# A change to a kernel

A Trainium2 kernel in Tile. Each change is traced through the code before it is run; then its result is given, and at the end why.

## The inputs

From the reference program:

~~~python
D_MODEL = 1024
BATCH = 1
SEQ = 2048
DEPTH = 1
DEC_BATCH = 1
DEC_SEQ = 32
PAST_LEN = 512
CHUNK = 64
D_MIX = D_MODEL
W_GROUP = D_MIX // 4
POOL_WINDOWS = (2, 4, 8, 16)
N_POOL_GROUPS = len(POOL_WINDOWS)
POOL_GC = W_GROUP // N_POOL_GROUPS
POOL_HIST = max(POOL_WINDOWS) - 1
CONF_K = 31
SCONV_K = 3
MLP_CHUNK = 128
MLP_HEADS = 4
MLP_HD = W_GROUP // MLP_HEADS
D_IN = 8 * W_GROUP
D_FF = ((-(-8 * D_MODEL // 3) + 255) // 256) * 256
EPS = 1e-6
kernel_name = "hybrid_streaming_encoder_step"
_drawn_inputs = setup_inputs
def setup_inputs(seed: int = 0) -> dict:
    key = jax.random.key(seed)
    ks = jax.random.split(key, 24)
    nrm = lambda k, s, sc: jax.random.normal(k, s, jnp.float32) * sc
    return {
        "x_prompt": nrm(ks[0], (BATCH, SEQ, D_MODEL), 1.0),
        "x_sample": nrm(ks[1], (DEC_BATCH, DEC_SEQ, D_MODEL), 1.0),
        "state_pool": nrm(ks[2], (DEPTH, DEC_BATCH, POOL_HIST, W_GROUP), 1.0),
        "state_conv": nrm(ks[3], (DEPTH, DEC_BATCH, CONF_K - 1, W_GROUP), 0.5),
        "state_short_conv": nrm(ks[4], (DEPTH, DEC_BATCH, SCONV_K - 1, W_GROUP), 0.5),
        "g_mix": 1.0 + nrm(ks[5], (DEPTH, D_MODEL), 0.1),
        "w_in": nrm(ks[6], (DEPTH, D_MODEL, D_IN), D_MODEL ** -0.5),
        "w_pool": nrm(ks[7], (DEPTH, N_POOL_GROUPS, POOL_GC, POOL_GC), POOL_GC ** -0.5),
        "pool_scale": 1.0 + nrm(ks[8], (DEPTH, W_GROUP), 0.1),
        "w_conf_dw": nrm(ks[9], (DEPTH, CONF_K, W_GROUP), CONF_K ** -0.5),
        "b_conf_dw": nrm(ks[10], (DEPTH, W_GROUP), 0.02),
        "conf_ln_g": 1.0 + nrm(ks[11], (DEPTH, W_GROUP), 0.1),
        "conf_ln_b": nrm(ks[12], (DEPTH, W_GROUP), 0.02),
        "w_sconv": nrm(ks[13], (DEPTH, SCONV_K, W_GROUP), SCONV_K ** -0.5),
        "w_s": nrm(ks[14], (DEPTH, MLP_HEADS, MLP_CHUNK, MLP_CHUNK), MLP_CHUNK ** -0.5),
        "b_s": 1.0 + nrm(ks[15], (DEPTH, MLP_HEADS, MLP_CHUNK), 0.1),
        "w_out": nrm(ks[16], (DEPTH, D_MIX, D_MODEL), D_MIX ** -0.5),
        "g_ffn": 1.0 + nrm(ks[17], (DEPTH, D_MODEL), 0.1),
        "w_gate": nrm(ks[18], (DEPTH, D_MODEL, D_FF), D_MODEL ** -0.5),
        "w_up": nrm(ks[19], (DEPTH, D_MODEL, D_FF), D_MODEL ** -0.5),
        "w_down": nrm(ks[20], (DEPTH, D_FF, D_MODEL), D_FF ** -0.5),
        "g_final": 1.0 + nrm(ks[21], (D_MODEL,), 0.1),
    }
def setup_inputs(seed=0):
    import zlib
    import numpy as np
    out = dict(_drawn_inputs(seed))
    spreads = {}
    factors = {'b_conf_dw': 5.712, 'conf_ln_b': 8.0}
    for name, (base, spread) in spreads.items():
        noise = np.random.default_rng([zlib.crc32(name.encode()), seed]).standard_normal(out[name].shape)
        drawn = base * np.exp(spread * noise) if base else spread * noise
        out[name] = __import__('jax').numpy.asarray(drawn.astype(out[name].dtype))
    for name, factor in factors.items():
        out[name] = (out[name] * factor).astype(out[name].dtype)
    return out
~~~

## The kernel

This version passes the check below. Parts that the changes do not touch are left out, as marked.

~~~python
# ... lines 1 to 3 stand in the diff
from concourse import mybir
from concourse._compat import with_exitstack
F32 = mybir.dt.float32
F32R = mybir.dt.float32r
AF = mybir.ActivationFunctionType
ALU = mybir.AluOpType
P = 128
D = 1024
KT = D // P
T_PROMPT = 2048
T_SAMPLE = 32
T = T_PROMPT + T_SAMPLE
C = 416
NCH = T // C
TB = 104
NTB = C // TB
NIN = 16
# ... lines 21 to 33 stand in the diff
_o = 0
for _n, _w in (
    ("g_mix", 8), ("g_ffn", 8), ("g_final", 8), ("pool_scale", 2), ("b_conf", 2),
    ("ln_g", 2), ("ln_b", 2), ("w_conf", 62), ("w_sconv", 6), ("rc", 30),
):
# ... lines 39 to 41 left out
def tail(p):
    lo, hi = PASSES[p][0] * C, (PASSES[p][-1] + 1) * C
    if hi <= T_PROMPT:
        return hi - lo, 0
    return T_PROMPT - lo, hi - T_PROMPT
def pieces(p, h):
    n0, n1 = tail(p)
    out = []
    for src, dst, n in ((h, 0, n0), (h + n0 + h, n0, n1)):
        while n:
            m = min(n, C - dst % C)
            out.append((src, dst, m))
            src, dst, n = src + m, dst + m, n - m
    return out
def width(p, h):
    n0, n1 = tail(p)
    return h + n0 + (h + n1 if n1 else 0)
@with_exitstack
def trunk_kernel(ctx: ExitStack, tc: tile.TileContext, a):
    nc = tc.nc
    PSUM = bass.MemoryType.PSUM
    ctx.enter_context(tc.manual_schedule(engines=MANUAL))
# ... lines 64 to 74 stand in the diff
        return par[:, OFF[name] + i : OFF[name] + i + 1]
    ident = const.tile([P, P], F32, name="ident")
    nc.gpsimd.memset(ident, 0.0)
    nc.gpsimd.affine_select(
        out=ident, in_=ident, compare_op=ALU.not_equal, fill=1.0, base=0,
        pattern=[[-1, P]], channel_multiplier=1,
    )
    ones = const.tile([P, P], F32, name="ones")
    nc.gpsimd.memset(ones, 1.0)
    mhalf = const.tile([P, NTB], F32, name="mhalf")
    nc.vector.memset(mhalf, -0.5)
    idle = ps_ax.tile([P, 512], F32, tag="ax", name="idle")
    for _ in range(8):
        nc.tensor.matmul(idle[:, :P], ones, ones, start=True, stop=True)
    warm = const.tile([P, NTB], F32, name="warm")
    nc.scalar.activation(out=warm, in_=mhalf, func=AF.Square)
    def row(name):
        return rowp.tile([P, C], F32, tag="row", name=name, bufs=6)
    def weight(pool, src, lo_eng, cuts=1, between=None, raw=None):
        hi = pool.tile([P, KT, P], F32R, tag="whi", name="whi")
        lo = pool.tile([P, KT, P], F32R, tag="wlo", name="wlo")
        hf, lf = (t.rearrange("p k m -> p (k m)") for t in (hi, lo))
        if raw is None:
            raw = wts.tile([P, D], F32, tag="raw", name="raw", bufs=2)
        n = D // cuts
        for q in range(cuts):
            o = slice(q * n, (q + 1) * n)
            nc.sync.dma_start(out=raw[:, o], in_=src[:, o])
            nc.scalar.copy(out=hf[:, o], in_=raw[:, o])
            lo_eng.tensor_sub(out=lf[:, o], in0=raw[:, o], in1=hf[:, o].bitcast(F32))
            if between:
                between(q)
        return hi, lo
    def sum_tok(ssum):
        tok = ps_ax.tile([P, 512], F32, tag="ax", name="tok")
# ... lines 110 to 114 left out
    def rsqrt_of(toks, scale, n=NTB, rt=None):
        ms = rowp.tile([P, NTB], F32, tag="ms", name="ms")
        w = n // len(toks)
        for j, tok in enumerate(toks):
            nc.vector.tensor_scalar(
                out=ms[:TB, j * w : (j + 1) * w], in0=tok, scalar1=scale, scalar2=EPS,
                op0=ALU.mult, op1=ALU.add,
            )
        if rt is None:
            rt = rowp.tile([P, NTB], F32, tag="rt", name="rt", bufs=6)
        nc.gpsimd.tensor_tensor(out=rt[:TB, :n], in0=ms[:TB, :n], in1=mhalf[:TB, :n], op=ALU.pow)
        return rt
    def diagonal(rt, n=NTB):
        dg = row("dg")
        nc.vector.tensor_mul(
            out=dg[:TB, : n * TB].rearrange("p (j n) -> p j n", j=n),
            in0=ident[:TB, :TB].rearrange("p (j n) -> p j n", j=1).broadcast_to([TB, n, TB]),
            in1=rt[:TB, :n].rearrange("p (j n) -> p j n", n=1).broadcast_to([TB, n, TB]),
        )
        return dg
    def spread(rt, n=NTB, dg=None):
        dg = diagonal(rt, n) if dg is None else dg
        rb = ps_ax.tile([P, 512], F32, tag="ax", name="rb")
        nc.tensor.matmul(rb[:, : n * TB], ones[:TB], dg[:TB, : n * TB], start=True, stop=True)
        return rb
    def spread_far(rt):
        line = dramp.tile([NTB, TB], F32, tag="line", name="line")
        nc.sync.dma_start(out=line.rearrange("j q -> q j"), in_=rt[:TB])
        r = row("rs")
        nc.sync.dma_start(out=r, in_=line.rearrange("(o j) q -> o (j q)", o=1).broadcast_to([P, C]))
        return r
    def squares(x, add_eng, acc, cost=0.55):
        for k in range(KT):
# ... lines 148 to 150 left out
            else:
                sq = row("sq")
# ... lines 153 to 155 left out
    def scaled_parts(x, gname, r, hi, lo, lo_eng, cost=0.9):
        late = None
        def rest(k, f):
            lo_eng(k).tensor_sub(out=lo[:, k], in0=f, in1=hi[:, k].bitcast(F32))
        for k in range(KT):
            f = row("f")
            nc.vector.scalar_tensor_tensor(
                out=f, in0=x(k), scalar=col(gname, k), in1=r[:, :C], op0=ALU.mult, op1=ALU.mult
            )
            nc.scalar.copy(out=hi[:, k], in_=f)
            if late:
                rest(*late)
            late = k, f
            yield cost
        rest(*late)
    def shared(k):
        return nc.gpsimd if k % 3 == 2 else nc.vector
    def product(out, w, x, beside=None, start=True, stop=True):
        n = len(x)
        for k, (whi, wlo, xhi, xlo) in enumerate(x_w(w, x)):
            if beside:
                beside(k)
            nc.tensor.matmul(out, whi, xhi, start=start and k == 0, stop=False)
            nc.tensor.matmul(out, wlo, xhi, start=False, stop=False)
            nc.tensor.matmul(out, whi, xlo, start=False, stop=stop and k == n - 1)
    def x_w(w, x):
        for (whi, wlo), (xhi, xlo) in zip(w, x):
            yield whi, wlo, xhi, xlo
    def ktiles(pair):
# ... lines 185 to 191 stand in the diff
    ahead = []
    spare = []
    active = [3]
    WAIT, LATE, DONE = object(), object(), object()
    debt = [0.0]
    def fill(budget):
        budget -= debt[0]
        late = []
        i = 0
        while budget > 0 and i < min(active[0], len(ahead)):
            step = next(ahead[i], DONE)
            if step is DONE:
                ahead.pop(i)
            elif step is WAIT or step is LATE:
                if step is LATE:
                    late.append(ahead[i])
                i += 1
            else:
                budget -= step
        while budget > 0 and spare:
            step = next(spare[0], DONE)
            if step is DONE:
                spare.pop(0)
            elif step is WAIT:
                break
            else:
                budget -= step
        for g in late:
            while (step := next(g, DONE)) is not WAIT:
                if step is DONE:
                    ahead.remove(g)
                    break
                budget -= step
        debt[0] = max(-budget, 0.0)
    made = {}
    def need(*names):
        for name in names:
            for _ in made[name]:
                pass
    def start(name, gen, spot=None):
        made[name] = gen
        ahead.insert(len(ahead) if spot is None else spot, gen)
    mh = {}
    def mixed_parts(c):
        hi = hlp.tile([P, KT, C], F32R, tag="hl", name="mhi")
        lo = hlp.tile([P, KT, C], F32R, tag="hl", name="mlo")
        late = None
        def rest(k):
            nc.vector.tensor_sub(
                out=lo[:, k : k + 2], in0=mix[c][:, k : k + 2], in1=hi[:, k : k + 2].bitcast(F32)
            )
        mh[c] = ktiles((hi, lo))
        for k in (4, 6, 0, 2):
            nc.scalar.copy(out=hi[:, k : k + 2], in_=mix[c][:, k : k + 2])
            if late is not None:
                rest(late)
            late = k
            yield 0.9
# ... lines 250 to 263 stand in the diff
        for m0 in range(0, KT, 2):
            w = {m: ktiles(weight(wts, a["w_out"][m], nc.gpsimd)) for m in (m0, m0 + 1)}
            for c in chunks:
                need(("mixed", c))
                for m in w:
                    ps = ps_mm.tile([P, 512], F32, tag="mm", name="ps")
                    product(ps[:, :C], [w[m][k] for k in order], [mh[c][k] for k in order])
                    if (c, m) in then:
                        then[c, m]()
                    fill(3.7)
# ... lines 274 to 281 stand in the diff
        def load_mixer_consts():
            nc.sync.dma_start(out=wpool, in_=a["wpool"])
            nc.sync.dma_start(out=wst, in_=a["wst"])
            nc.sync.dma_start(out=bsb, in_=a["bsb"])
            nc.gpsimd.affine_select(
                out=wst, in_=wst, compare_op=ALU.is_ge, fill=0.0, base=0,
                pattern=[[0, 4], [1, P]], channel_multiplier=-1,
            )
        rfirst = mconst.tile([P, C], F32, name="rfirst")
        def first_h():
            xr = bigp.tile([P, KT, C], F32, tag="big", name="xr")
            hi = hlp.tile([P, KT, C], F32R, tag="hl", name="hi")
            lo = hlp.tile([P, KT, C], F32R, tag="hl", name="lo")
            w = {}
            for m in (14, 15):
                w[m] = [wts.tile([P, KT, P], F32R, tag=t, name=t) for t in ("whi", "wlo")]
                w[m].append(wts.tile([P, D], F32, tag="raw", name="raw", bufs=2))
            def split(m, q, lo_eng):
                whi, wlo, raw = w[m]
                o, k = slice(2 * q * P, 2 * (q + 1) * P), slice(2 * q, 2 * q + 2)
                nc.sync.dma_start(out=raw[:, o], in_=a["w_in"][m][:, o])
                nc.scalar.copy(out=whi[:, k], in_=raw[:, o].rearrange("p (k m) -> p k m", k=2))
                lo_eng.tensor_sub(
                    out=wlo[:, k], in0=raw[:, o].rearrange("p (k m) -> p k m", k=2), in1=whi[:, k].bitcast(F32)
                )
# ... lines 307 to 334 left out
        def halo(buf, name, h, p):
            n0, n1 = tail(p)
# ... lines 337 to 342 left out
        def keep(buf, name, h, p):
            if p + 1 < len(PASSES):
                n0, _ = tail(p)
                prev[name] = segp.tile([P, 2, h], F32, tag="keep_" + name, name="keep")
                nc.gpsimd.tensor_copy(out=prev[name], in_=buf[:, :, n0 : n0 + h])
        def states(buf, name, h, p):
            keep(buf, name, h, p)
            n0, n1 = tail(p)
# ... lines 351 to 368 left out
                        ps = ps_mm.tile([P, 512], F32, tag="mm", name="ps")
# ... lines 370 to 374 left out
        def in_v(p, products):
            chunks = PASSES[p]
            n0, n1 = tail(p)
# ... lines 378 to 387 left out
                mix[c] = bigp.tile([P, KT, C], F32, tag="big", name="mix")
# ... lines 389 to 466 left out
        def in_gates(p, h, then=()):
# ... lines 468 to 486 left out
                tp = ps_ax.tile([P, 512], F32, tag="ax", name="tp")
# ... lines 488 to 495 left out
                mx = ps_ax.tile([P, 2, 2, P], F32, tag="ax", name="mx")
# ... lines 497 to 530 left out
        def pooling(p, pz):
            late = None
            def multiply(c, t, cuts, lo, sa):
                ps = ps_ax.tile([P, 512], F32, tag="ax", name="pp")
# ... lines 535 to 539 left out
            for c in PASSES[p]:
                cuts = conv_pieces(p, 15, c)
                lo = cuts[0][0] - 15
# ... lines 543 to 545 left out
                    sa = segp.tile([P, 30 + C], F32, tag="sum", name="sa", bufs=2)
# ... lines 547 to 594 left out
        def normed_silu(p, c, cv):
# ... lines 596 to 601 left out
            total = ps_ax.tile([P, 512], F32, tag="ax", name="total")
# ... lines 603 to 619 left out
            tok = sum_tok(q0)
            yield LATE
            rt = rsqrt_of([tok], 1.0 / 256.0)
            yield WAIT
            rb = spread_far(rt)
# ... lines 625 to 637 left out
        rt = {}
        def stats(c):
            rt[c] = rowp.tile([P, NTB], F32, tag="rt", name="rt", bufs=6)
            for js in ((0, 1, 2), (3,)):
                xt = bigp.tile([P, KT * C], F32, tag="big", name="xt")
# ... lines 643 to 650 left out
        def normed(c):
            need(("stats", c))
            r = spread_far(rt[c])
            yield WAIT
            yield WAIT
            hi = hlp.tile([P, KT, C], F32R, tag="hl", name="hi")
            lo = hlp.tile([P, KT, C], F32R, tag="hl", name="lo")
            h[c] = ktiles((hi, lo))
            yield from scaled_parts(rows_from_dram(c), "g_mix", r, hi, lo, shared, 1.0)
        w, h[0] = first_h()
        raw = bigp.tile([P, KT * C], F32, tag="big", name="raw")
        w[4] = ktiles(weight(wts, a["w_in"][4], nc.vector, 2, raw=raw[:, :D]))
        w[2] = ktiles(weight(wts, a["w_in"][2], nc.vector, 2, raw=raw[:, D : 2 * D]))
        for _ in stats(0):
            pass
        pre = {}
        for ms in ((14, 15), (4,), (2,)):
            for m in ms:
                pre[0, m] = ps_mm.tile([P, 512], F32, tag="mm", name="ps")
# ... lines 670 to 674 left out
        dg = diagonal(rt[0])
        w[5] = ktiles(weight(wts, a["w_in"][5], nc.vector, 2))
        load_mixer_consts()
        rb = spread(rt[0], NTB, dg)
        nc.scalar.copy(out=rfirst, in_=rb[:, :C])
        in_v(0, project(0, h, 14, 15, w=w, pre=pre))
        start(("stats", 1), stats(1))
        start(("h", 1), normed(1))
# ... lines 683 to 686 left out
        in_gates(0, h, {(0, 12): lambda: start(("h", 2), normed(2), 0)})
# ... lines 688 to 693 left out
        need(("pooling", 0), ("normed", 0), ("stats", 3), ("stats", 4))
        in_gates(1, h, {
            (1, 13): lambda: (start(("mixed", 0), mixed_parts(0), 0), start(("h", 3), normed(3), 0)),
        })
        for _ in w_out_pass(0, {(0, 5): lambda: start(("h", 4), normed(4), 0)}):
            pass
        in_v(2, project(2, h, 14, 15))
# ... lines 701 to 707 stand in the diff
            (4, 13): lambda: start(("mixed", 2), mixed_parts(2), 0),
        })
        for i, _ in enumerate(w_out_pass(1, {
            (1, 7): lambda: start(("mixed", 3), mixed_parts(3), 0),
            (2, 7): lambda: start(("mixed", 4), mixed_parts(4), 0),
# ... lines 713 to 937 stand in the diff
    "o_v": (P, 2, T_SAMPLE),
}
def kernel(**inputs):
    import numpy as np
    import concourse.bacc as bacc
    from concourse.bass_utils import run_bass_kernel_spmd
    i = {k: np.asarray(v) for k, v in inputs.items()}
    def rows(v, n):
        return v.reshape(n, P).T
    def taps(w):
        return w.reshape(w.shape[0], 2, P).transpose(2, 1, 0).reshape(P, -1)
    def hist(s):
        return np.ascontiguousarray(s[0, 0].reshape(s.shape[2], 2, P).transpose(2, 1, 0))
    def units(w):
        return np.ascontiguousarray(w.reshape(KT, P, -1, P).transpose(2, 1, 0, 3).reshape(-1, P, D))
# ... lines 953 to 956 left out
    par = np.concatenate(
        [
            rows(i["g_mix"][0], 8), rows(i["g_ffn"][0], 8), rows(i["g_final"], 8),
            rows(i["pool_scale"][0], 2), rows(i["b_conf_dw"][0], 2), rows(i["conf_ln_g"][0], 2),
            rows(i["conf_ln_b"][0], 2), taps(i["w_conf_dw"][0]), taps(i["w_sconv"][0]), rc.reshape(P, 30),
# ... lines 962 to 969 left out
    ins = {
        "x": x.reshape(NCH, C, KT, P).transpose(0, 3, 2, 1),
        "xt": x.reshape(NCH, NTB, TB, D),
# ... lines 973 to 975 left out
        "w_gate": units(i["w_gate"][0]),
        "w_up": units(i["w_up"][0]),
        "w_down": i["w_down"][0].reshape(NFB, P, D),
        "wpool": wpool,
        "wst": i["w_s"][0].transpose(2, 0, 1),
        "bsb": np.repeat(i["b_s"][0].reshape(2, 2, P), 64, axis=1).transpose(1, 0, 2),
# ... lines 982 to 988 left out
        v = np.ascontiguousarray(v)
        arrays["in_" + name] = v
        aps[name] = nc.dram_tensor("in_" + name, v.shape, F32, kind="ExternalInput").ap()
    for name, shape in OUTS.items():
        aps[name] = nc.dram_tensor("out_" + name, shape, F32, kind="ExternalOutput").ap()
# ... lines 994 to 1000 stand in the diff
    return (
        y[:T_PROMPT][None].copy(), y[T_PROMPT:][None].copy(),
        state("o_pool", 0), state("o_pool", 1),
        state("o_conv", 0), state("o_conv", 1),
        state("o_short", 0), state("o_short", 1),
        r["out_o_v"].transpose(2, 1, 0).reshape(1, 1, T_SAMPLE, 256).copy(),
    )
~~~

## The check

Each version is built for the chip and then run in the instruction-level simulator with its race detector on. The run must end, and the outputs must be finite and agree with the reference within bounds. A version can fail by a data race, a semaphore race, a deadlock, NaN or inf, wrong values, a read of memory that it has not written, or a refusal by the build. The simulator fills memory that was never written with NaN and refuses most reads of bytes that still belong to an earlier tile. Tile gives a tile its slot at its first write; tiles of one tag take their slots in the order in which the code first writes them, while other ready work may be reordered; a deadlock over slots is found when the kernel is built. The race detector takes semaphore waits and drains, with what follows from them, as order. Queue order serves between TensorE's matmuls and transposes, except in the row-tile case below; on another engine it does not order a compute instruction's write after an earlier compute instruction's read, whatever the distance. It also counts as data races, when nothing orders them, two engines on one PSUM bank and 32-partition quadrant, reads included; two matmuls from different row tiles of one tiling mode into one bank and quadrant; and two Pool instructions in which different Q7 cores both read or both write the same 16 partitions, the cores being counted from each operand's start partition. A wait on an engine's compute instruction covers its earlier compute instructions. Most reads of SBUF or PSUM bytes last written under another tensor's name are refused, padding included.

## Change 1, to the kernel above

~~~diff
--- before.py
+++ after.py
@@ -1,3 +1,4 @@
+import itertools
 from contextlib import ExitStack
 import concourse.bass as bass
 import concourse.tile as tile
@@ -21,13 +22,19 @@
 DFF = 2816
 NFB = DFF // P
 EPS = 1e-6
-EARLY = 4
-LAST = 2
-CLOSE = 3
-STEPS = (5, 7)
+FCH = (348, 348, 346, 346, 346, 346)
+FO = tuple(sum(FCH[:i]) for i in range(len(FCH)))
+FN = 348
+FTB = 116
+FNB = FN // FTB
+FPASSES = ((0, 1), (2, 3), (4, 5))
+NG = NFB // 2
+H = KT // 2
+ORDER = ("p1", "p5", "p7", "p6", "p2", "p3", "p4")
+DOWNS = (1, 1, 2, 1, 1, 2, 1, 1, 2, 1, 1, 2, 0, 0)
+LEAD = 3
 MANUAL = {mybir.EngineType.DVE, mybir.EngineType.PE}
 PASSES = ((0,), (1, 2), (3, 4))
-FFN_PASSES = ((0, 1, 2), (3, 4))
 HV = 96
 WINDOWS = (2, 4, 8, 16)
 OFF = {}
@@ -64,11 +71,12 @@
     const = ctx.enter_context(tc.tile_pool(name="const", bufs=1))
     bigp = ctx.enter_context(tc.tile_pool(name="bigp", bufs=NCH))
     rowp = ctx.enter_context(tc.tile_pool(name="rowp", bufs=2))
-    hlp = ctx.enter_context(tc.tile_pool(name="hlp", bufs=4))
-    wts = ctx.enter_context(tc.tile_pool(name="wts", bufs=3))
     dramp = ctx.enter_context(tc.tile_pool(name="dramp", bufs=2, space=bass.MemoryType.DRAM))
     ps_mm = ctx.enter_context(tc.tile_pool(name="ps_mm", bufs=5, space=PSUM))
     ps_ax = ctx.enter_context(tc.tile_pool(name="ps_ax", bufs=3, space=PSUM))
+    mixers = ExitStack()
+    hlp = mixers.enter_context(tc.tile_pool(name="hlp", bufs=4))
+    wts = mixers.enter_context(tc.tile_pool(name="wts", bufs=3))
     par = const.tile([P, NPAR], F32, name="par")
     nc.sync.dma_start(out=par, in_=a["par"])
     def col(name, i):
@@ -185,7 +193,6 @@
         hi, lo = pair
         return [(hi[:, k], lo[:, k]) for k in range(KT)]
     x2 = {}
-    rt2 = {}
     mix = {}
     def rows_of(c):
         return lambda k: x2[c][:, k]
@@ -250,14 +257,18 @@
         rest(late)
         x2[c] = bigp.tile([P, KT, C], F32, tag="big", name="x2")
         nc.sync.dma_start(out=x2[c], in_=a["x"][c])
+    x2d = dramp.tile([P, KT, T], F32, tag="x2d", name="x2d", bufs=1)
+    rline = dramp.tile([NCH * NTB, TB], F32, tag="rline", name="rline", bufs=1)
     def ffn_stats(c, add_eng=lambda k: nc.vector):
+        nc.sync.dma_start(out=x2d[:, :, c * C : (c + 1) * C], in_=x2[c])
         acc = row("ssum")
         yield from squares(lambda k: x2[c][:, k], add_eng, acc)
         yield WAIT
         tok = sum_tok(acc)
         yield LATE
-        rt2[c] = rsqrt_of([tok], 1.0 / D)
+        rt2 = rsqrt_of([tok], 1.0 / D)
         yield WAIT
+        nc.sync.dma_start(out=rline[c * NTB : (c + 1) * NTB].rearrange("j q -> q j"), in_=rt2[:TB])
     def w_out_pass(p, then=()):
         chunks = PASSES[p]
         order = (4, 5, 6, 7, 0, 1, 2, 3)
@@ -274,8 +285,8 @@
                     nc.vector.tensor_add(out=x2[c][:, m], in0=ps[:, :C], in1=x2[c][:, m])
             yield
     with ExitStack() as st:
-        mconst = st.enter_context(tc.tile_pool(name="mconst", bufs=1))
-        segp = st.enter_context(tc.tile_pool(name="segp", bufs=1))
+        mconst = st.enter_context(tc.tile_pool(name="mconst", bufs=1, side="right"))
+        segp = st.enter_context(tc.tile_pool(name="segp", bufs=1, side="right"))
         wpool = mconst.tile([P, 2, P], F32, name="wpool")
         wst = mconst.tile([P, 4, P], F32, name="wst")
         bsb = mconst.tile([P, 2, P], F32, name="bsb")
@@ -701,7 +712,7 @@
         in_pool(2, h)
         in_glu(2, h)
         in_short(2, h)
-        ahead.append(ffn_stats(0))
+        start(("fstats", 0), ffn_stats(0))
         need(("pooling", 1), ("normed", 1), ("normed", 2))
         in_gates(2, h, {
             (3, 13): lambda: start(("mixed", 1), mixed_parts(1), 0),
@@ -713,225 +724,383 @@
         })):
             if i == 2:
                 need(("taps", 2), ("normed", 3), ("normed", 4), ("pooling", 2))
-    f2 = ctx.enter_context(tc.tile_pool(name="f2", bufs=2))
-    dwts = ctx.enter_context(tc.tile_pool(name="dwts", bufs=1))
-    hidp = ctx.enter_context(tc.tile_pool(name="hidp", bufs=6))
+    f2 = ctx.enter_context(tc.tile_pool(name="f2", bufs=3, side="right", reuse_waits="tile"))
+    rows2 = ctx.enter_context(tc.tile_pool(name="rows2", bufs=10, side="right", reuse_waits="tile"))
+    def rowf(name):
+        return rows2.tile([P, FN], F32, tag="rowf", name=name)
     f = {}
-    def f_of(c):
-        pool = f2 if c in (0, 3) else hlp
-        r = spread_far(rt2[c])
+    places = {}
+    HOLD = object()
+    def parts(name):
+        pool, tag = {"p1": (f2, "f2"), "p5": (f2, "f2"), "p7": (f2, "f2"), "p3": (places.get("f3"), "f3")}.get(
+            name, (bigp, "big")
+        )
+        t = pool.tile([P, 2, H, FN], F32R, tag=tag, name="f_" + name)
+        return t[:, 0], t[:, 1]
+    def halves(p):
+        for c in STATS_OF[p]:
+            need(("fstats", c))
+        n = FCH[FPASSES[p][0]]
+        r = []
+        for c in FPASSES[p]:
+            rs = rowf("rs")
+            nc.sync.dma_start(
+                out=rs[:, :n],
+                in_=rline.rearrange("(o j) q -> o (j q)", o=1)[:, FO[c] : FO[c] + n].broadcast_to([P, n]),
+            )
+            r.append(rs)
+        yield WAIT
+        f[p] = {}
+        engs = [nc.gpsimd, nc.vector]
+        def split(name, kk, src):
+            if name not in f[p]:
+                f[p][name] = parts(name)
+            hi, lo = f[p][name]
+            nc.scalar.copy(out=hi[:, kk, :n], in_=src)
+            engs[0].tensor_sub(out=lo[:, kk, :n], in0=src, in1=hi[:, kk, :n].bitcast(F32))
+            engs.append(engs.pop(0))
+        def normed(i, k):
+            c = FPASSES[p][i]
+            x = rowf("xf")[:, :n]
+            nc.sync.dma_start(out=x, in_=x2d[:, k, FO[c] : FO[c] + n])
+            nc.vector.scalar_tensor_tensor(
+                out=x, in0=x, scalar=col("g_ffn", k), in1=r[i][:, :n], op0=ALU.mult, op1=ALU.mult
+            )
+            return x
+        for kk in range(H):
+            f11 = normed(0, kk)
+            yield 0.8
+            split("p1", kk, f11)
+            f12 = normed(1, kk)
+            yield 0.8
+            t1 = rowf("t1")[:, :n]
+            nc.vector.tensor_sub(out=t1, in0=f12, in1=f11)
+            split("p5", kk, t1)
+            yield 1.0
+            f22 = normed(1, kk + H)
+            yield 0.8
+            t2 = f11
+            nc.vector.tensor_sub(out=t2, in0=f22, in1=t1)
+            t3 = t1
+            nc.vector.tensor_sub(out=t3, in0=f22, in1=f12)
+            split("p7", kk, t3)
+            yield 1.6
+            split("p6", kk, t2)
+            f21 = normed(0, kk + H)
+            yield 1.2
+            split("p2", kk, f21)
+            if p:
+                split("p3", kk, f22)
+            yield 0.4
+            t4 = f12
+            nc.vector.tensor_sub(out=t4, in0=f21, in1=t2)
+            split("p4", kk, t4)
+            yield 1.0
+        if p == 0:
+            yield HOLD
+            for kk in range(H):
+                f22 = normed(1, kk + H)
+                yield 0.8
+                split("p3", kk, f22)
+    STATS_OF = [sorted({t // C for i in q for t in (FO[i], FO[i] + FCH[i] - 1)}) for q in FPASSES]
+    for c in PASSES[1]:
+        start(("fstats", c), ffn_stats(c))
+    made["f", 0] = halves(0)
+    early = itertools.takewhile(lambda s: s is not HOLD, made["f", 0])
+    ahead.append(early)
+    for _ in w_out_pass(2):
+        pass
+    for _ in early:
+        pass
+    if early in ahead:
+        ahead.remove(early)
+    mixers.close()
+    f3 = ctx.enter_context(tc.tile_pool(name="f3", bufs=1, reuse_waits="tile"))
+    places["f3"] = f3
+    fw = ctx.enter_context(tc.tile_pool(name="fw", bufs=5, reuse_waits="tile"))
+    hidp = ctx.enter_context(tc.tile_pool(name="hidp", bufs=10, reuse_waits="tile"))
+    def raw_of(src, g, h):
+        raw = fw.tile([P, 2, H * P], F32, tag="raw", name="raw", bufs=3)
+        nc.sync.dma_start(
+            out=raw, in_=a[src][2 * g : 2 * g + 2, :, h * H * P : (h + 1) * H * P].rearrange("b p d -> p b d")
+        )
+        return raw
+    def weight_parts(src, tag="w", **bufs):
+        hi = fw.tile([P, H, P], F32R, tag=tag + "hi", name="whi", **bufs)
+        lo = fw.tile([P, H, P], F32R, tag=tag + "lo", name="wlo", **bufs)
+        hf, lf = (t.rearrange("p k m -> p (k m)") for t in (hi, lo))
+        nc.scalar.copy(out=hf, in_=src)
+        nc.gpsimd.tensor_sub(out=lf, in0=src, in1=hf.bitcast(F32))
+        return hi, lo
+    def operands(src, g):
+        r1, r2 = raw_of(src, g, 0), raw_of(src, g, 1)
+        a11, a21, a12, a22 = r1[:, 0], r1[:, 1], r2[:, 0], r2[:, 1]
+        def total(in0, in1, add=False):
+            s = fw.tile([P, H * P], F32, tag="sum", name="sum", bufs=3)
+            (nc.vector.tensor_add if add else nc.vector.tensor_sub)(out=s, in0=in0, in1=in1)
+            return s
+        yield None
+        yield weight_parts(a11)
+        s1 = total(a21, a22, add=True)
+        yield weight_parts(s1)
+        yield weight_parts(total(a11, a21))
+        s2 = total(s1, a11)
+        yield weight_parts(s2)
+        yield weight_parts(a12)
+        yield weight_parts(total(a12, s2))
+        yield weight_parts(a22)
+    class Ahead:
+        def __init__(self):
+            self.blocks = [(src, g) for _ in FPASSES for g in range(NG) for src in ("w_gate", "w_up")]
+            self.gens = {}
+            self.done = {}
+            self.made = 0
+        def load(self, i):
+            if i < len(self.blocks) and i not in self.gens:
+                self.gens[i] = operands(*self.blocks[i])
+                next(self.gens[i])
+        def upto(self, step):
+            while self.made <= step and self.made < 7 * len(self.blocks):
+                i = self.made // 7
+                self.load(i)
+                self.done[self.made] = next(self.gens[i])
+                self.made += 1
+        def take(self, step):
+            self.upto(step + LEAD)
+            return self.done.pop(step)
+    wq = Ahead()
+    def wide(w, x, n, ps, start, stop):
+        whi, wlo = w
+        xhi, xlo = x
+        for k in range(H):
+            nc.tensor.matmul(ps, whi[:, k], xhi[:, k, :n], start=start and k == 0, stop=False)
+            nc.tensor.matmul(ps, wlo[:, k], xhi[:, k, :n], start=False, stop=False)
+            nc.tensor.matmul(ps, whi[:, k], xlo[:, k, :n], start=False, stop=stop and k == H - 1)
+    xs = {}
+    downs = []
+    def down(c, m, w, hid):
+        n = FCH[c]
+        ps = ps_ax.tile([P, 512], F32, tag="ax", name="pd")[:, :n]
+        for i, ((whi, wlo), (hhi, hlo)) in enumerate(zip(w, hid)):
+            nc.tensor.matmul(ps, whi[:, m % H], hhi[:, :n], start=i == 0, stop=False)
+            nc.tensor.matmul(ps, wlo[:, m % H], hhi[:, :n], start=False, stop=False)
+            nc.tensor.matmul(ps, whi[:, m % H], hlo[:, :n], start=False, stop=i == 1)
+        nc.vector.tensor_add(out=xs[c][:, m, :n], in0=ps, in1=xs[c][:, m, :n])
+    def run_downs(k):
+        for _ in range(min(k, len(downs))):
+            downs.pop(0)()
+    step = [0]
+    def block(p, evac):
+        n = FCH[FPASSES[p][0]]
+        bank = {}
+        def out(name):
+            bank[name] = ps_mm.tile([P, 512], F32, tag="mm", name="pw")[:, :n]
+            return bank[name]
+        def form(name, ps, start, stop):
+            w = wq.take(step[0])
+            wide(w, f[p][name], n, ps, start, stop)
+        def then(k):
+            run_downs(DOWNS[step[0] % 14])
+            step[0] += 1
+        form("p1", out("a"), True, False)
+        fill(0.9)
+        r1 = rowf("r1")[:, :n]
+        nc.scalar.copy(out=r1, in_=bank["a"])
+        then(0)
+        form("p5", out("d"), True, False)
+        fill(1.0)
+        then(1)
+        form("p7", out("e"), True, False)
+        fill(0.6)
+        then(2)
+        form("p6", out("b"), True, True)
+        fill(0.6)
+        u2 = rowf("u2")[:, :n]
+        nc.vector.tensor_add(out=u2, in0=bank["b"], in1=r1)
+        u3 = rowf("u3")[:, :n]
+        nc.vector.tensor_add(out=u3, in0=bank["e"], in1=u2)
+        evac((1, 1), bank["d"], u3)
+        then(3)
+        form("p2", bank["a"], False, True)
+        fill(0.3)
+        evac((0, 0), bank["a"], None)
+        then(4)
+        form("p3", bank["d"], False, True)
+        fill(0.6)
+        evac((0, 1), bank["d"], u2)
+        then(5)
+        form("p4", bank["e"], False, True)
+        fill(0.6)
+        evac((1, 0), bank["e"], u2)
+        then(6)
+    def ffn_pair(p, g):
+        n = FCH[FPASSES[p][0]]
+        sg, hid = {}, {}
+        def gate(q, ps, plus):
+            s = rowf("sg")[:, :n]
+            if plus is not None:
+                nc.vector.tensor_add(out=s, in0=ps, in1=plus)
+                ps = s
+            nc.scalar.activation(out=s, in_=ps, func=AF.Silu)
+            sg[q] = s
+        def up(q, ps, plus):
+            s = sg[q]
+            if plus is not None:
+                u = rowf("up")[:, :n]
+                nc.vector.tensor_add(out=u, in0=ps, in1=plus)
+                nc.gpsimd.tensor_mul(out=s, in0=u, in1=s)
+            else:
+                nc.vector.tensor_mul(out=s, in0=ps, in1=s)
+            hi = hidp.tile([P, FN], F32R, tag="hid", name="hhi")
+            lo = hidp.tile([P, FN], F32R, tag="hid", name="hlo")
+            nc.scalar.copy(out=hi[:, :n], in_=s)
+            nc.vector.tensor_sub(out=lo[:, :n], in0=s, in1=hi[:, :n].bitcast(F32))
+            hid[q] = hi, lo
+        block(p, gate)
+        block(p, up)
+        return hid
+    def down_later(p, g, hid, by_chunk=False):
+        w = {}
+        def wd(h):
+            if h not in w:
+                w[h] = []
+                for i in range(2):
+                    raw = fw.tile([P, H * P], F32, tag="rawd", name="raw", bufs=2)
+                    nc.sync.dma_start(out=raw, in_=a["w_down"][2 * g + i, :, h * H * P : (h + 1) * H * P])
+                    w[h].append(weight_parts(raw, "d", bufs=4))
+            return w[h]
+        order = [(m, i) for m in range(KT) for i in range(2)]
+        if by_chunk:
+            order = [(m, i) for i in range(2) for m in range(KT)]
+        for m, i in order:
+            downs.append(
+                lambda m=m, i=i: down(FPASSES[p][i], m, wd(m // H), [hid[0, i], hid[1, i]])
+            )
+        return wd
+    def token_scales(toks):
+        ms = rowp.tile([P, NTB], F32, tag="ms", name="ms")
+        w = FNB // len(toks)
+        for j, tok in enumerate(toks):
+            nc.vector.tensor_scalar(
+                out=ms[:FTB, j * w : (j + 1) * w], in0=tok, scalar1=1.0 / D, scalar2=EPS,
+                op0=ALU.mult, op1=ALU.add,
+            )
+        rt = rowp.tile([P, NTB], F32, tag="rt", name="rt", bufs=6)
+        nc.gpsimd.tensor_tensor(out=rt[:FTB, :FNB], in0=ms[:FTB, :FNB], in1=mhalf[:FTB, :FNB], op=ALU.pow)
+        return rt
+    def sums(tok, sq, j, start=True, stop=True):
+        nc.tensor.matmul(tok, sq[:, j * FTB : (j + 1) * FTB], ones[:, :1], start=start, stop=stop)
+    def whole(sq, n):
+        if n < FN:
+            nc.gpsimd.memset(sq[:, n:FN], 1.0)
+    def finish(c):
+        n = FCH[c]
+        x = xs[c]
+        acc = rowf("ssum")
+        whole(acc, n)
+        for k in range(KT):
+            sq = acc if k == 0 else rowf("sq")
+            nc.scalar.activation(out=sq[:, :n], in_=x[:, k, :n], func=AF.Square)
+            if k:
+                nc.vector.tensor_add(out=acc[:, :n], in0=acc[:, :n], in1=sq[:, :n])
+            yield 0.8
+        yield WAIT
+        tok = ps_ax.tile([P, 512], F32, tag="ax", name="tok")
+        for j in range(FNB):
+            sums(tok[:FTB, j : j + 1], acc, j)
+        yield LATE
+        rt = token_scales([tok[:FTB, :FNB]])
+        yield WAIT
+        line = dramp.tile([FNB, FTB], F32, tag="line2", name="line")
+        nc.sync.dma_start(out=line.rearrange("j q -> q j"), in_=rt[:FTB, :FNB])
+        r = rowf("rs")
+        nc.sync.dma_start(out=r, in_=line.rearrange("(o j) q -> o (j q)", o=1).broadcast_to([P, FN]))
         yield WAIT
         yield WAIT
-        hi = pool.tile([P, KT, C], F32R, tag="hl", name="fhi")
-        lo = pool.tile([P, KT, C], F32R, tag="hl", name="flo")
-        f[c] = ktiles((hi, lo))
-        yield from scaled_parts(lambda k: x2[c][:, k], "g_ffn", r, hi, lo, shared)
-    start(("f", 0), f_of(0))
-    ahead.extend(ffn_stats(c) for c in PASSES[1])
-    for _ in w_out_pass(2, {
-        (4, 5): lambda: start(("f", 1), f_of(1)),
-        (3, 7): lambda: start(("f", 2), f_of(2)),
-    }):
-        pass
-    downs = []
-    def run_downs(n):
-        for _ in range(min(n, len(downs))):
-            downs.pop(0)()
-    def down(c, m, w, hid):
-        ps = ps_mm.tile([P, 512], F32, tag="mm", name="pd")
-        product(ps[:, :C], [w[m]], [hid])
-        nc.vector.tensor_add(out=x2[c][:, m], in0=ps[:, :C], in1=x2[c][:, m])
-    def finish(c, add_eng=lambda k: nc.vector, on_pool=()):
-        yield from ffn_stats(c, add_eng)
-        if not on_pool:
-            r = spread_far(rt2[c])
-            yield WAIT
-        else:
-            dg = diagonal(rt2[c])
-            yield WAIT
-            r = spread(rt2[c], NTB, dg)
-        yield WAIT
-        if on_pool:
-            rs = row("rs")
-            nc.scalar.copy(out=rs, in_=r[:, :C])
-            for k in on_pool:
-                g = row("g")
-                nc.scalar.activation(out=g, in_=x2[c][:, k], func=AF.Copy, scale=col("g_final", k))
-                nc.gpsimd.tensor_mul(out=x2[c][:, k], in0=g, in1=rs)
         for k in range(KT):
-            if k not in on_pool:
-                nc.vector.scalar_tensor_tensor(
-                    out=x2[c][:, k], in0=x2[c][:, k], scalar=col("g_final", k), in1=r[:, :C],
-                    op0=ALU.mult, op1=ALU.mult,
-                )
-                yield 0.56
-        nc.sync.dma_start(out=a["y"][c], in_=x2[c])
-    def downs_last(c, pairs, o, beside):
-        n = o.stop - o.start
-        ps = {}
-        def begin(m):
-            ps[m] = ps_mm.tile([P, 512], F32, tag="mm", name="pd")[:, :n]
-            (w, x) = pairs[0]
-            product(ps[m], [w[m]], [[t[:, o] for t in x]], stop=False)
-        for m in range(EARLY):
-            begin(m)
-        for m in range(KT):
-            (w, x) = pairs[1]
-            product(ps[m], [w[m]], [[t[:, o] for t in x]], start=False)
-            nc.vector.tensor_add(out=x2[c][:, m, o], in0=ps[m], in1=x2[c][:, m, o])
-            beside(m)
-            if m + EARLY < KT:
-                begin(m + EARLY)
-    def finish_last(c, rt, j0, j1):
-        o = slice(j0 * TB, j1 * TB)
-        n = (j1 - j0) * TB
-        dg = diagonal(rt, j1 - j0)
-        yield
-        r = spread(rt, j1 - j0, dg)
-        yield
-        rs = row("rs")
-        nc.scalar.copy(out=rs[:, :n], in_=r[:, :n])
-        for k in range(KT):
-            if k % 4 == 3:
-                g = row("g")
-                nc.scalar.activation(out=g[:, :n], in_=x2[c][:, k, o], func=AF.Copy, scale=col("g_final", k))
-                nc.gpsimd.tensor_mul(out=x2[c][:, k, o], in0=g[:, :n], in1=rs[:, :n])
-            else:
-                nc.vector.scalar_tensor_tensor(
-                    out=x2[c][:, k, o], in0=x2[c][:, k, o], scalar=col("g_final", k), in1=r[:, :n],
-                    op0=ALU.mult, op1=ALU.mult,
-                )
-            if k % 4 == 3:
-                nc.sync.dma_start(out=a["y"][c][:, k - 3 : k + 1, o], in_=x2[c][:, k - 3 : k + 1, o])
-                yield
-    def gate(c, w, n=3.2):
-        ps = ps_mm.tile([P, 512], F32, tag="mm", name="pg")
-        need(("f", c))
-        product(ps[:, :C], w, f[c])
-        fill(n)
-        sg = row("sg")
-        nc.scalar.activation(out=sg, in_=ps[:, :C], func=AF.Silu)
-        return sg
-    def up(c, w, sg, beside=None, lo_eng=nc.gpsimd):
-        ps = ps_mm.tile([P, 512], F32, tag="mm", name="pu")
-        product(ps[:, :C], w, f[c], beside)
-        if not beside:
-            fill(2.8)
-        nc.vector.tensor_mul(out=sg, in0=ps[:, :C], in1=sg)
-        hi = hidp.tile([P, C], F32R, tag="hid", name="hhi")
-        lo = hidp.tile([P, C], F32R, tag="hid", name="hlo")
-        nc.scalar.copy(out=hi, in_=sg)
-        lo_eng.tensor_sub(out=lo, in0=sg, in1=hi.bitcast(F32))
-        return hi, lo
-    def down_later(c, wd, hid):
-        for m in range(KT):
-            downs.append(lambda m=m: down(c, m, wd, hid))
-    for p, chunks in enumerate(FFN_PASSES):
-        after = FFN_PASSES[p + 1] if p + 1 < len(FFN_PASSES) else ()
-        for b in range(NFB):
-            if b == NFB - 1 and not after:
-                break
-            each = -(-len(downs) // (2 * len(chunks) - 1))
-            wg = ktiles(weight(wts, a["w_gate"][b], nc.gpsimd))
-            hid = {}
-            sg = {}
-            if b == NFB - 1:
-                active[0] = 2
-                for c in after:
-                    made["f", c] = f_of(c)
-                ahead.append(made["f", after[0]])
-            if b in (0, NFB - 1):
-                wu = ktiles(weight(wts, a["w_up"][b], nc.gpsimd))
-                for i, c in enumerate(chunks):
-                    sg[c] = gate(c, wg)
-                    run_downs(each)
-                    if b and i + 1 < len(after):
-                        ahead.append(made["f", after[i + 1]])
-                    hid[c] = up(c, wu, sg[c])
-                    run_downs(each)
-            else:
-                for c in chunks:
-                    sg[c] = gate(c, wg)
-                    run_downs(each)
-                wu = ktiles(weight(wts, a["w_up"][b], nc.gpsimd))
-                for c in chunks:
-                    hid[c] = up(c, wu, sg[c])
-                    run_downs(each)
-            wd = ktiles(weight(dwts, a["w_down"][b], nc.gpsimd))
-            for c in chunks:
-                if b == NFB - 2 and c == NCH - 1:
-                    pairs = [(wd, hid[c])]
+            nc.vector.scalar_tensor_tensor(
+                out=x[:, k, :n], in0=x[:, k, :n], scalar=col("g_final", k), in1=r[:, :n],
+                op0=ALU.mult, op1=ALU.mult,
+            )
+            yield 0.8
+        nc.sync.dma_start(out=a["y"][:, :, FO[c] : FO[c] + n], in_=x[:, :, :n])
+    def residual(p):
+        for c in FPASSES[p]:
+            xs[c] = bigp.tile([P, KT, FN], F32, tag="big", name="xs")
+            nc.sync.dma_start(out=xs[c][:, :, : FCH[c]], in_=x2d[:, :, FO[c] : FO[c] + FCH[c]])
+    last = len(FPASSES) - 1
+    wq.upto(2)
+    for p in range(len(FPASSES)):
+        need(("f", p))
+        for g in range(NG):
+            hid = ffn_pair(p, g)
+            if g == 0:
+                if p:
+                    need(*(("finish", c) for c in FPASSES[p - 1]))
                 else:
-                    down_later(c, wd, hid[c])
-            if b == 0:
-                active[0] = 1
-                ahead.extend(ffn_stats(c) if not p else finish(c) for c in FFN_PASSES[1 - p])
-    b = NFB - 1
-    first, last = FFN_PASSES[-1]
-    wg, wu, wd = (ktiles(weight(wts, a[n][b], nc.gpsimd)) for n in ("w_gate", "w_up", "w_down"))
-    sg = gate(first, wg)
-    run_downs(4)
-    hid = up(first, wu, sg)
-    run_downs(4)
-    down_later(first, wd, hid)
+                    for c in PASSES[2]:
+                        start(("fstats", c), ffn_stats(c))
+                residual(p)
+            wd = down_later(p, g, hid, by_chunk=p == last and g == NG - 1)
+            wd(0)
+        if p < last:
+            made["f", p + 1] = halves(p + 1)
+            ahead.insert(0, made["f", p + 1])
+            active[0] = 1
+            while downs:
+                run_downs(1)
+                fill(2.0)
+            for c in FPASSES[p]:
+                start(("finish", c), finish(c))
+    ca, cb = FPASSES[last]
+    n = FCH[cb]
     run_downs(KT)
     ctx.enter_context(
         tc.manual_schedule(engines={mybir.EngineType.Pool, mybir.EngineType.Activation})
     )
-    ahead.append(finish(first, lambda k: nc.vector, (1, 3, 5, 7)))
-    sg = gate(last, wg, 9.0)
-    hid = up(last, wu, sg, lambda k: fill(9.0) if k in (3, 5, 7) else None, nc.vector)
-    pairs.append((wd, hid))
-    n0, n1 = LAST * TB, C - LAST * TB
-    o0, o1 = slice(0, n0), slice(n0, C)
-    sq = {}
-    parts = []
-    def sums(tok, sq, start, stop):
-        nc.tensor.matmul(tok, sq, ones[:, :1], start=start, stop=stop)
-    def first_squares(m):
-        fill(0.6)
-        sq[m] = row("sq")[:, :n0]
-        nc.scalar.activation(out=sq[m], in_=x2[last][:, m, o0], func=AF.Square)
-        for d in {1: (1,), 3: (1, 2), 5: (1,), 7: (1,)}.get(m, ()):
-            nc.gpsimd.tensor_add(out=sq[m], in0=sq[m], in1=sq[m - d])
-    def second_sums(m):
-        for j, t in enumerate(tok1):
-            sums(t, sq1[m][:, j * TB : (j + 1) * TB], m == 1, m == KT - 1)
-    def second_squares(m):
-        q = m % (C // n1)
-        if not q:
-            parts.append(row("sq"))
-        if m == CLOSE:
-            tok = ps_ax.tile([P, 512], F32, tag="ax", name="tok")
-            for j in range(LAST):
-                for k in (3, 5, 7):
-                    sums(tok[:TB, j : j + 1], sq[k][:, j * TB : (j + 1) * TB], k == 3, k == 7)
-            rt = rsqrt_of([tok[:TB, :LAST]], 1.0 / D, LAST)
-            sq.clear()
-            sq["end"] = finish_last(last, rt, 0, LAST)
-        sq1[m] = parts[-1][:, q * n1 : (q + 1) * n1]
-        nc.scalar.activation(out=sq1[m], in_=x2[last][:, m, o1], func=AF.Square)
-        if m in STEPS:
-            next(sq["end"])
+    ahead.append(finish(ca))
+    toks = [ps_mm.tile([P, 512], F32, tag="mm", name="tok")[:FTB, :1] for _ in range(FNB)]
+    prev_sq = None
+    for m in range(KT):
+        run_downs(1)
+        sq = row("sq")[:, :FN]
+        whole(sq, n)
+        nc.scalar.activation(out=sq[:, :n], in_=xs[cb][:, m, :n], func=AF.Square)
         if m in (1, 3, 5):
-            nc.gpsimd.tensor_add(out=sq1[m], in0=sq1[m], in1=sq1[m - 1])
-        if m in (4, 6):
-            second_sums(m - 3)
-    downs_last(last, pairs, o0, first_squares)
-    tok1 = [ps_ax.tile([P, 512], F32, tag="ax", name="tok")[:TB, :1] for _ in range(LAST, NTB)]
-    sq1 = {}
-    downs_last(last, pairs, o1, second_squares)
-    for m in (5, 6, 7):
-        second_sums(m)
-    end = finish_last(last, rsqrt_of(tok1, 1.0 / D, NTB - LAST), LAST, NTB)
-    next(end)
-    next(end)
-    for _ in sq["end"]:
+            nc.gpsimd.tensor_add(out=sq, in0=sq, in1=prev_sq)
+        prev_sq = sq
+        fill(1.2)
+        if m in (1, 3, 5, 6, 7):
+            for j in range(FNB):
+                sums(toks[j], sq, j, m == 1, m == 7)
+    rt = token_scales(toks)
+    for _ in iter(lambda: fill(100.0) or bool(ahead), False):
         pass
-    for _ in end:
-        pass
+    dg = row("dg")
+    nc.vector.tensor_mul(
+        out=dg[:FTB, :FN].rearrange("p (j n) -> p j n", j=FNB),
+        in0=ident[:FTB, :FTB].rearrange("p (j n) -> p j n", j=1).broadcast_to([FTB, FNB, FTB]),
+        in1=rt[:FTB, :FNB].rearrange("p (j n) -> p j n", n=1).broadcast_to([FTB, FNB, FTB]),
+    )
+    r = ps_ax.tile([P, 512], F32, tag="ax", name="rb")
+    nc.tensor.matmul(r[:, :FN], ones[:FTB], dg[:FTB, :FN], start=True, stop=True)
+    rs = row("rs")
+    nc.scalar.copy(out=rs[:, :n], in_=r[:, :n])
+    for k in range(KT):
+        x = xs[cb][:, k, :n]
+        if k % 4 == 3:
+            g = row("g")
+            nc.scalar.activation(out=g[:, :n], in_=x, func=AF.Copy, scale=col("g_final", k))
+            nc.gpsimd.tensor_mul(out=x, in0=g[:, :n], in1=rs[:, :n])
+            nc.sync.dma_start(
+                out=a["y"][:, k - 3 : k + 1, FO[cb] : FO[cb] + n], in_=xs[cb][:, k - 3 : k + 1, :n]
+            )
+        else:
+            nc.vector.scalar_tensor_tensor(
+                out=x, in0=x, scalar=col("g_final", k), in1=r[:, :n], op0=ALU.mult, op1=ALU.mult
+            )
 OUTS = {
-    "y": (NCH, P, KT, C),
+    "y": (P, KT, T),
     "o_pool": (P, 2, 2, 15),
     "o_conv": (P, 2, 2, 30),
     "o_short": (P, 2, 2, 2),
@@ -994,7 +1163,7 @@
     with tile.TileContext(nc, schedule_with_timeline_sim=True) as tc:
         trunk_kernel(tc, aps)
     r = run_bass_kernel_spmd(nc, [arrays], core_ids=[0]).results[0]
-    y = r["out_y"].transpose(0, 3, 2, 1).reshape(T, D)
+    y = r["out_y"].transpose(2, 1, 0).reshape(T, D)
     def state(name, which):
         s = r["out_" + name][:, which]
         return s.transpose(2, 1, 0).reshape(1, 1, s.shape[2], 256).copy()
~~~

### Trace

1. The hunks, in order.
- Import and constants: `FCH`, `FO`, `FPASSES`, `DOWNS`, `LEAD` replace the old FFN constants.
- Pools: `hlp` and `wts` move to an `ExitStack` named `mixers`; `rt2` goes.
- `ffn_stats`: stores `x2[c]` to DRAM `x2d`, and its scales to DRAM `rline`.
- `mconst`, `segp` go to the right side; `ffn_stats(0)` gets a name.
- FFN: seven-product block multiply; pools `f2`, `rows2`, `f3`, `fw`, `hidp`; tag "big" holds operands and `xs`; PSUM banks a, d, e, b per block.
- `y` becomes (P, KT, T), and the host transpose follows.

2. Algebra. Weights come in the order a11, s1=a21+a22, a11-a21, s2=s1-a11, a12, a12-s2, a22, matching p1, p5, p7, p6, p2, p3, p4. Operands: t1=f12-f11, t2=f22-t1, t3=f22-f12, t4=f21-t2 (sign reversed). Bank a ends as p1+p2, the (0,0) block. d+u3 is p5+p7+p1+p6, the (1,1) block. d after p3, plus u2, is (0,1). e after p4 (already negated), plus u2, is (1,0). All four are right.

3. Tokens. 348·2+346·4 = 2080. `STATS_OF` is {0,1}, {1,2,3}, {3,4}, and each pass's ranges lie in those 416-token chunks. The two chunks of a pass have equal width. `y` (P,KT,T) transposed (2,1,0) gives token, then k·128+p. This closes.

4. Space while both weight pools and the right-side pools stand, in bytes: const about 1632; bigp 5·13312=66560; rowp 9984+256=10240; hlp 53248; wts 8·4096=32768; f2 3·11136=33408; rows2 14080. The sum is 211936 against about 208 KiB. It fits, narrowly. After `mixers.close()`: 78432 + f3 11136 + fw 59392 + hidp 14080 + 47488 = 210528. It fits.

5. PSUM. A block holds four of five "mm" banks. `nc.scalar.copy(out=r1, in_=bank["a"])` reads between p1 and p2 of one group; the PSUM page of the Trainium skill allows a synchronised read of a partial sum. Each DVE instruction has one PSUM input, and Pool gets only SBUF (`u`, `s`). Closed.

6. Is the "hid" tag short? Ten slots, eight per pair. When `evac((0, 0))` of the next `up` block runs, steps 0 to 10 have run 14 downs, so the eight old tiles and two new ones fill the tag. Old chunk-0 tiles end with down 15, emitted in the `then(4)` that follows. That down's matmuls are on PE, and their "ax" bank is freed by a DVE add emitted earlier. PE can pass the waiting DVE `lo` write, so the slots come free. Closed.

7. Tag "big", five slots, around `halves(0)`. `parts` sends p2, p6 and p4 to `bigp`. x2[0] and x2[1] are dead after `need(("fstats", c))`. x2[2] is read by `ffn_stats(2)`, ahead of `early` in `ahead`, and its squares come first there. So p6, p2, p4 take those three slots, and x2[3], x2[4] hold the other two. During pass 0 nothing is free.

8. Pass 0, g=0. After `ffn_pair(0, 0)` the code runs `start(("fstats", c), ffn_stats(c))` for c=3, 4. `start` only inserts the generators; nothing is emitted yet. Then `residual(0)` follows at once:
`xs[c] = bigp.tile([P, KT, FN], F32, tag="big", name="xs")` with a DMA as first write. xs[0] and xs[1] need the slots of x2[3] and x2[4], since p2, p4, p6 are read through all of pass 0. In passes 1 and 2 the branch has `need` on the old finishes first; this branch has none. Is the missing drain harmless, because the DMA merely waits?

9. What is emitted next. `down_later` queues 16 downs. For g=1, `form("p1", ...)` comes, then `fill(0.9)`. `active[0]` is 3, and fstats(3) starts: x2d DMA, then two squares steps at the 0.55 default cost (0.9, 0.35, -0.2). Then `then(0)` runs `DOWNS[0]` = 1 down, ending in
`nc.vector.tensor_add(out=xs[c][:, m, :n], in0=ps, in1=xs[c][:, m, :n])` on xs[0]. DVE is in `MANUAL`, so this add keeps its place in DVE order, before every later DVE add of fstats(3) and fstats(4).

10. Can x2[3] be released without those DVE adds? Its readers are the x2d DMA and the squares. Lines 148 to 150 and 153 to 155 are left out; the printed frame gives `sq = row("sq")` in the `else` arm, and `add_eng` defaults to `nc.vector`. With k=0 going straight to `acc`, row's six slots hold `acc` plus five `sq`. If k=0 and 1 precede the down, k=2 to 7 need six `sq` tiles and only five fit. The sixth needs a slot freed by a DVE add, which stands behind the blocked add. That is a cycle: DVE add on xs[0] → xs[0] DMA → slot of x2[3] → square 7 → row slot → DVE add of a square → DVE order.

11. Does the cycle depend on one slot? Suppose one more square got in and x2[3] were released. After `fill(1.0)`, less the 0.2 debt, `then(1)` runs the second down, i=1, on xs[1], which needs the slot of x2[4]. By then only about two more steps of fstats(3) have been emitted; fstats(4) has emitted none. fstats(4) needs a second `acc` and seven `sq` tiles from the same six-slot tag, behind the unfinished fstats(3) tiles, whose adds come later on DVE than the add on xs[1]. The cycle remains.

12. Could anything break it? Another free "big" slot: none, by step 7. An earlier drain of fstats(3): its first `need` is in `halves(1)`, after pass 0. Reordering: ACT and the DMA queues may reorder, but DVE may not. So the slots never come free.

13. Remaining places. Tag "rowf" peaks at about nine of ten: four `sg`, r1/u2/u3, and `acc` with `sq`. Columns 346 to 347 of `acc` and `sq` are filled by `whole`, so the sums read written data. The final `toks` use three of five "mm" banks. The loop after `token_scales(toks)` drains `ahead`. No fault there.

14. Weighing. Arithmetic, space and written-before-read hold. The fault found is the slot cycle of steps 8 to 12: `residual(0)` claims two "big" slots whose holders are released only by work placed later in DVE's fixed order. It does not depend on timing, and would be met when slots are assigned at build. The remaining doubt is the left-out lines of `squares`. The forecast is a deadlock.

Verdict before the run: it deadlocks (chance of passing: 9 in 100).

### Result

The version deadlocked.

~~~text
DeadlockException: Deadlock detected!
Tile xs_5441 (needed by I-5442, InstDMACopy from kernel.py::1030) is waiting for a slot of tag 'big' of pool 'bigp' (bufs=5); all of that tag's slots are held by f_p2_4679, f_p4_4683, f_p6_4673, x2_4351, x2_4415.
Tile raw_6191 (needed by I-6192, InstDMACopy from kernel.py::969) is waiting for a slot of tag 'rawd' of pool 'fw' (bufs=2); all of that tag's slots are held by raw_5960, raw_5966.
Tile whi_5962 (needed by I-5964, InstTensorCopy from kernel.py::832) is waiting for a slot of tag 'dhi' of pool 'fw' (bufs=4); all of that tag's slots are held by whi_5447, whi_5453, whi_5695, whi_5701.
Tile raw_5863 (needed by I-5864, InstDMACopy from kernel.py::824) is waiting for a slot of tag 'raw' (without tag= or offset=, a tile's tag is its name) of pool 'fw' (bufs=3); all of that tag's slots are held by raw_5368, raw_5596, raw_5598.
Tile sq_5647 (needed by I-5648, InstActivation from kernel.py::161) is waiting for a slot of tag 'row' of pool 'rowp' (bufs=6); all of that tag's slots are held by sq_5509, sq_5512, sq_5542, sq_5578, sq_5616, ssum_5477.
Tile pd_5553 (needed by I-5554, InstMatmult from kernel.py::885) is waiting for a slot of tag 'ax' of pool 'ps_ax' (bufs=3); all of that tag's slots are held by pd_5484, pd_5515, pd_5545.
If the tiles on a line above must be live at the same time, raise bufs= for their tag or give some of them another tag.
  line 1163, in kernel: with tile.TileContext(nc, schedule_with_timeline_sim=True) as tc:
~~~

## Why change 1 failed

Another version passed the same check. Against the failing version:

~~~diff
--- before.py
+++ after.py
@@ -870,12 +870,13 @@
             return self.done.pop(step)
     wq = Ahead()
     def wide(w, x, n, ps, start, stop):
+        more = dict(skip_group_check=True)
         whi, wlo = w
         xhi, xlo = x
         for k in range(H):
-            nc.tensor.matmul(ps, whi[:, k], xhi[:, k, :n], start=start and k == 0, stop=False)
-            nc.tensor.matmul(ps, wlo[:, k], xhi[:, k, :n], start=False, stop=False)
-            nc.tensor.matmul(ps, whi[:, k], xlo[:, k, :n], start=False, stop=stop and k == H - 1)
+            nc.tensor.matmul(ps, whi[:, k], xhi[:, k, :n], start=start and k == 0, stop=False, **more)
+            nc.tensor.matmul(ps, wlo[:, k], xhi[:, k, :n], start=False, stop=False, **more)
+            nc.tensor.matmul(ps, whi[:, k], xlo[:, k, :n], start=False, stop=stop and k == H - 1, **more)
     xs = {}
     downs = []
     def down(c, m, w, hid):
@@ -898,7 +899,7 @@
             return bank[name]
         def form(name, ps, start, stop):
             w = wq.take(step[0])
-            wide(w, f[p][name], n, ps, start, stop)
+            wide(w, f[p][name], n, ps, start, True)
         def then(k):
             run_downs(DOWNS[step[0] % 14])
             step[0] += 1
@@ -1030,6 +1031,8 @@
             nc.sync.dma_start(out=xs[c][:, :, : FCH[c]], in_=x2d[:, :, FO[c] : FO[c] + FCH[c]])
     last = len(FPASSES) - 1
     wq.upto(2)
+    for c in PASSES[2]:
+        start(("fstats", c), ffn_stats(c))
     for p in range(len(FPASSES)):
         need(("f", p))
         for g in range(NG):
@@ -1038,8 +1041,7 @@
                 if p:
                     need(*(("finish", c) for c in FPASSES[p - 1]))
                 else:
-                    for c in PASSES[2]:
-                        start(("fstats", c), ffn_stats(c))
+                    need(*(("fstats", c) for c in PASSES[2]))
                 residual(p)
             wd = down_later(p, g, hid, by_chunk=p == last and g == NG - 1)
             wd(0)
~~~

In pass 0, after the first `ffn_pair(0, 0)`, the code runs `start(("fstats", c), ffn_stats(c))` for chunks 3 and 4, which only queues generators, and then `residual(0)`, whose `xs` tiles need "big" slots. The message lists all five as held: f_p2, f_p4, f_p6, and two `x2` tiles, likely those of chunks 3 and 4.

Those `x2` tiles are freed only after the squares of `ffn_stats`, emitted later by `fill`. Between them stand downs whose `tensor_add` into `xs` is on DVE, an engine in `MANUAL`, so its order is fixed. The add waits for xs_5441. The later square adds stand behind it, so the "row" tiles (ssum_5477 and five `sq`) are not released and sq_5647 gets no slot. `x2` is never released. The waits on "ax", "raw", "rawd" and "dhi" are likely consequences.

The rule comes from the message and code: a tile's slot must be freeable without work placed behind its own waiter in a fixed engine order. The repair starts the two generators before the pass loop and drains them with `need(*(("fstats", c) for c in PASSES[2]))` before `residual(p)`. That cures the cycle. The `skip_group_check` and `form` edits do not touch it.

On a chip. The build stops while the instructions are being ordered, so no program exists and nothing reaches a chip.

The trace in hindsight. Steps 8 to 10 decided it: the slot holders and the row tag with one `ssum` and five `sq` match the message, and the blocked DVE order fits its three held `pd` tiles. Step 10 rested partly on the left-out lines of `squares`; the message's one `ssum` and five `sq` fit its reading. Step 13's "peaks at about nine of ten" was unproven, since its list leaves out `up`, `rs` and the "rowf" tiles of `halves`; its "No fault there" is borne out, because the repaired version passes with the same tag and the same closing code. Step 5 closed the `stop=False` read of bank "a" by the PSUM page alone; the passing version sets `stop` to True and adds `skip_group_check=True`, so whether the simulator accepts the first form is not run.

To carry over. When a tile takes a slot whose holder is released by a queued generator, check that the generator is drained before the tile's first write, and that no instruction on a manually ordered engine that uses the new tile precedes the releasing work.
